# A change to a kernel

A Trainium2 kernel in raw Bass for eight cores. Each change is traced through the code before it is run; then its result is given, and at the end why.

## The inputs

From the reference program:

~~~python
D_MODEL = 2048
BATCH = 2
SEQ = 4096
DEPTH = 1
HEAD_DIM = 128
HEADS_PER_GROUP = 8
DILATED_GROUPS = ((128, 1), (512, 4), (2048, 16))
N_ATTN_GROUPS = len(DILATED_GROUPS)
ATTN_QKV = N_ATTN_GROUPS * HEADS_PER_GROUP * HEAD_DIM
ATTN_OUT = HEADS_PER_GROUP * HEAD_DIM
BLK = 128
ROPE_THETA = 500000.0
ROT_DIM = HEAD_DIM // 4
POOL_SIZES = (2, 4, 8, 16)
POOL_WIDTH = D_MODEL // 2
POOL_GROUP = POOL_WIDTH // len(POOL_SIZES)
IN_COLS = 3 * ATTN_QKV + ATTN_OUT + 2 * POOL_WIDTH + 2 * D_MODEL
NORM_EPS = 1e-6
kernel_name = "hybrid_dilated_attn_pool_gated_merge"
def setup_inputs(seed: int = 0) -> dict:
    key = jax.random.key(seed)
    ks = jax.random.split(key, 12)
    f = jnp.float32
    x = jax.random.normal(ks[0], (BATCH, SEQ, D_MODEL), f)
    norm_gain = 1.0 + 0.02 * jax.random.normal(ks[1], (D_MODEL,), f)
    w_in = jax.random.normal(ks[2], (D_MODEL, IN_COLS), f) * D_MODEL ** -0.5
    b_gates = 0.02 * jax.random.normal(ks[3], (2 * D_MODEL,), f)
    q_norm_gain = 1.0 + 0.02 * jax.random.normal(ks[4], (HEAD_DIM,), f)
    k_norm_gain = 1.0 + 0.02 * jax.random.normal(ks[5], (HEAD_DIM,), f)
    pool_maps = jax.random.normal(ks[6], (len(POOL_SIZES), POOL_GROUP, POOL_GROUP), f) * POOL_GROUP ** -0.5
    pool_scale = 1.0 + 0.1 * jax.random.normal(ks[7], (POOL_WIDTH,), f)
    w_branch_attn = jax.random.normal(ks[8], (ATTN_OUT, D_MODEL), f) * ATTN_OUT ** -0.5
    w_branch_pool = jax.random.normal(ks[9], (POOL_WIDTH, D_MODEL), f) * POOL_WIDTH ** -0.5
    w_out = jax.random.normal(ks[10], (D_MODEL, D_MODEL), f) * D_MODEL ** -0.5
    return {"x": x, "norm_gain": norm_gain, "w_in": w_in, "b_gates": b_gates,
            "q_norm_gain": q_norm_gain, "k_norm_gain": k_norm_gain,
            "pool_maps": pool_maps, "pool_scale": pool_scale,
            "w_branch_attn": w_branch_attn, "w_branch_pool": w_branch_pool, "w_out": w_out}
~~~

## The kernel

This version passes the check below. Parts that the changes do not touch are left out, as marked.

~~~python
from collections import defaultdict, namedtuple
from contextlib import ExitStack
import numpy as np
import ml_dtypes
import concourse.bass as bass
import concourse.mybir as mybir
from concourse.bass_utils import run_bass_kernel_spmd
F32 = mybir.dt.float32
BF16 = mybir.dt.bfloat16
AF = mybir.ActivationFunctionType
ALU = mybir.AluOpType
D = 2048
KC = 16
W0 = 512
SEQ = 4096
EPS = 1e-6
NHEAD = 8
SQ128 = float(np.sqrt(128.0))
BQ, BK, BV, BZA, BU, BZP, BG = 0, 24, 48, 72, 80, 88, 96
C_QG, C_KG, C_PS, C_BG, C_IC, C_GN, C_QH, C_KH = 0, 1, 2, 10, 42, 106, 122, 123
NCST = 124
# ... lines 22 to 33 left out
WROW = {k: i for i, k in enumerate(weight_rows())}
def cut(a, b, most=512):
# ... lines 36 to 40 left out
NVST, NKST = 7, 5
FIRST = 4
class Kind:
    def __init__(self, name, n, late, hl, halo, own, stat):
        self.name, self.n, self.late, self.hl = name, n, late, hl
        self.own = own
        self.halo = []
# ... lines 48 to 51 left out
        assert r in (0, 16)
        self.nh = len(self.halo)
# ... lines 54 to 63 left out
def _masks(kd):
# ... lines 65 to 76 left out
    if kd.late:
        halo = ((k < kd.hl) & (k >= kd.hl + m - 128)).astype(np.float32)
# ... lines 79 to 92 left out
KINDS = [
# ... lines 94 to 113 left out
NOUT = max(kd.n for kd in KINDS)
XCOLS = max(kd.xcols for kd in KINDS)
NTB = max(kd.ntab for kd in KINDS)
NMSK = 512 * max(len(kd.masks) for kd in KINDS)
# ... lines 118 to 124 left out
class Common:
    def __init__(self, nc):
# ... lines 127 to 129 left out
        self.cst, o = self.put(nc, "cst", o, [128, NCST + 4], F32)
# ... lines 131 to 135 left out
        self.end = up32(o)
        halo = [kd for kd in KINDS if kd.nh]
# ... lines 138 to 157 left out
def layout(nc, kd, com):
    n_, LATE, HL, NH = kd.n, kd.late, kd.hl, kd.nh
    base, limit = com.base, com.limit
    M = Bag()
    up = up32
    def one(name, off, shape, dt):
        n = int(np.prod(shape[1:])) * (2 if dt == BF16 else 4)
        assert off % 32 == 0 and off + n <= limit, (kd.name, name, off, n, limit)
        return nc.alloc_sbuf_tensor_at("s_" + kd.name + name, shape, dt, offset=base + off), up(off + n)
    def many(name, k, off, shape, dt):
        ts = []
        for i in range(k):
            t, off = one(f"{name}{i}", off, shape, dt)
            ts.append(t)
        return ts, off
    o = com.end
    M.sq, o = many("sq", 2, o, [128, 512], BF16)
    M.rr, o = many("rr", 2, o, [128, 512], F32)
    HW = 16 + n_
    o_hO = o
    M.hO, o = one("hO", o, [128, KC, HW], BF16)
    o_hL = o_hend = o
    if LATE:
        M.hL, o = one("hL", o, [128, KC, 16, LATE // 16], BF16)
    OW = com.ow
    M.w = list(com.w)
    if NH:
        t, o = many("w", 12, OW + 4096 * FIRST, [128, KC, 128], BF16)
        X = OW + 8 * 4096
    else:
        t, o = many("wl", 2, o_hend, [128, KC, 128], BF16)
        assert o <= OW
        r, o = many("w", 2, OW + 4096 * FIRST, [128, KC, 128], BF16)
        t, X = t + r, o
    M.w += t
    M.xs = list(com.xs)
    M.hR, M.acc = com.hR, com.acc
    M.sqf = [com.sqf]
    if NH:
        M.kst, o = many("kst", NKST, o, [128, 512], BF16)
        M.vst, o = many("vst", kd.nvst, o, [128, 768 if HL < 128 else 512], BF16)
        assert o + halo_rooms(kd)[1] <= com.o_hR
        offs = [0, o, o + up(2 * KC * kd.size[1]), com.o_hR, o]
        M.hT = [com.hR[:, :, 0:kd.size[0]]]
        M.hT += [one(f"hT{c}", offs[c], [128, KC, kd.size[c]], BF16)[0] for c in range(1, NH)]
        x1, off = many("xt", 8, o_hO, [128, 2 * kd.size[1]], F32)
        M.xs += x1
        M.rsb0, off = one("rsb_0", off, [128, W0], F32)
        M.erow, off = one("erow", off, [1, W0], BF16)
# ... lines 207 to 220 stand in the diff
    M.ez, o = many("ez", 2, o, [128, 512], F32)
    o_pT = X
    M.E, o = many("E", 4, o, [128, 512], BF16)
    M.Es, o = many("Es", 2, o, [128, 256], BF16)
    M.S16, o = one("S16", o, [128, n_], BF16)
    def early(o):
        M.o_msk = o
        M.msk, o = one("msk", o, [128, 512 * len(kd.masks)], BF16)
        M.o_vT = o
        M.vT, o = many("vT", 2, o, [128, VTW], BF16)
        M.tabb, o = one("tabb", o, [128, 2, kd.ntab], BF16)
        M.rotb, o = one("rotb", o, [128, kd.nx], BF16)
        M.qS, o = many("qS", 4, o, [128, n_], BF16)
        return o
    kS, vS = [None] * 3, [None] * 3
    M.kS, M.vS = kS, vS
    def keys0(o):
        kS[0], o = many("kS0", 2, o, [128, K0W], BF16)
        return o
    def values0(o):
        vS[0], o = many("v0", 2, o, [128, NV0, 128], BF16)
        return o
    def keys1(o):
        kS[1], o = many("kS1", 2, o, [128, K1W], BF16)
        return o
    def values1(o):
        vS[1], o = many("v1", 2, o, [128, 4 * NV1, 128], BF16)
        return o
    def group2(o):
        kS[2], o = many("k2", 2, o, [128, K2W], BF16)
# ... lines 251 to 264 left out
    M.aT, o = one("aT", o, [128, NHEAD, n_], BF16)
    if NH:
        need = 1024 * len(kd.masks) + 4 * VTW + 4 * kd.ntab + 2 * kd.nx + 8 * n_ + 4 * K0W + 64
        o_top = (limit - need) // 32 * 32
        assert o_top >= max(o, com.o_hR + 16384), (kd.name, o_top, o)
        o = keys0(early(o_top))
    o_end2 = o
    if not NH:
        x1, off = many("xt", 3, X, [128, 2 * kd.size[1]], F32)
        M.xs += x1
        t, off = one("sqfy", off, [128, 2 * W0], F32)
        M.sqf.append(t)
        M.rsb0, off = one("rsb_0", off, [128, W0], F32)
        M.rsb, off = many("rsb", 2, off, [128, W0], F32)
        M.erow, off = one("erow", off, [1, W0], BF16)
        assert off <= M.o_msk
    UW = M.UW = 16 + n_
    M.dT, o_d = one("dT", o_dT, [128, 8, n_], BF16)
    assert o_d + 64 <= (o_aT if NH else o_k2)
    M.u0, o = many("u0", 2, o_hL if LATE else M.o_vT, [128, UW], F32)
    M.ue, o = many("ue", 1, o, [128, UW], F32)
    assert not LATE or o <= OW
    t, o = one("ue1", M.o_vT if LATE else o, [128, UW], F32)
    M.ue.append(t)
    M.pm, o_tz = one("pmw", o, [128, KC * 128], BF16)
    M.pT, o = one("pT", o_pT, [128, 8, n_], BF16)
    M.mT, o = one("mT", o, [128, KC, n_], BF16)
    assert o <= o_dT
    M.dfix, _ = one("dfix", o_d, [128, 16], F32)
    M.xr, o = many("xr", 4, o_dT, [128, 512], F32)
    M.ob, o = many("ob", 3, o, [128, 512], F32)
# ... lines 296 to 302 stand in the diff
    out, order = [], []
    def weight(key):
        order.append(key)
        return len(order) - 1
    def span(back):
        return ([(-back, back)] if back else []) + kd.own
    if kd.nh:
        v = [weight(("b", BV + 16 + h)) for h in range(NHEAD)]
        k = [weight(("b", BK + 16 + h)) for h in range(NHEAD)]
        for cs in ([0], [1], [2], [3], [4])[0:kd.nh]:
            for what, ws in (("v", v), ("k", k)):
                for h in range(NHEAD):
                    for c in cs:
                        out.append((what, h, 2, c, 0, kd.size[c], ws[h]))
    for h in range(NHEAD):
        units = []
        for g in range(3):
            back = (128, 512, 0)[g] if kd.late else 0
            for what, blk in (("K", BK), ("V", BV), ("Q", BQ)):
                sp = kd.own if what == "Q" else span(back)
                units.append((what, g, ("b", blk + 8 * g + h), sp))
        units.append(("Z", 0, ("b", BZA + h), kd.own))
        if not kd.nh and h == 0:
# ... lines 326 to 328 left out
            for m in range(len(kd.own)):
                for (what, g, _, sp), w in zip(first, ws):
                    out.append((what, h, g, m, *sp[m], w))
        for what, g, key, sp in units:
# ... lines 333 to 339 left out
    for b in range(8):
        w = weight(("b", BZP + b))
        for m, (a, n) in enumerate(kd.own):
            out.append(("P", b, 0, m, a, n, w))
    for b in range(KC):
        for g in range(2):
            w = weight(("b", BG + 16 * g + b))
            for m, (a, n) in enumerate(kd.own):
                out.append(("G", b, g, m, a, n, w))
        w = weight(("y", b))
        for m, (a, n) in enumerate(kd.own):
            for g in range(2):
                out.append(("Y", b, g, m, a, n, w))
    for b in range(16):
        w = weight(("o", b))
        for m, (a, n) in enumerate(kd.own):
            out.append(("O", b, 0, m, a, n, w))
    return out, order
def jobs_of(kd, g, M):
    n_, NH, HL = kd.n, kd.nh, kd.hl
    C16 = n_ // 16
    hb = 1 if kd.late else 0
    out = []
    def pair(kb, vb, qa, qall, qb, mask):
        n0, n1 = qa[1], qb[1]
        mm = [(kb[0], qa[0], 0, n0), (kb[2], qb[0], n0, n1), (kb[1], qall, 256, n0 + n1)]
        pv = [(vb[1], 256, 0, n0 + n1, True, False), (vb[0], 0, 0, n0, False, n1 == 0), (vb[2], n0, n0, n1, False, True)]
        return dict(nq=n0 + n1, mask=mask, halves=2, mm=[x for x in mm if x[3]], pv=[x for x in pv if x[3]])
# ... lines 368 to 374 stand in the diff
            n0, n1 = kr(b), max(kr(b + 1), 0)
            p = b - 1 if b + hb else b
            jobs.append(pair([kb(p), kb(b), kb(b + 1)], [vb(p), vb(b), vb(b + 1)], (q(128 * b, n0), n0),
                             q(128 * b, n0 + n1), (q(128 * b + 128, n1), n1), "full" if b + hb else "cut"))
            jobs[-1]["sum"] = (lambda t, b=b, w=n0 + n1: t[:, 128 * b:128 * b + w]), (lambda t, w=n0 + n1: t[:, 0:w])
        for j in range(0, len(jobs), 2):
            js = jobs[j:j + 2]
            w = sum(x["nq"] for x in js)
            out.append((js, lambda t, j=j, w=w: t[:, 256 * j:256 * j + w], lambda t, w=w: t[:, 0:w]))
    elif g == 1:
# ... lines 385 to 391 stand in the diff
        for r in range(4):
            p = -1 if hb else 0
            jobs.append(pair([kb(r, p), kb(r, 0), kb(r, 1)], [vb(r, p), vb(r, 0), vb(r, 1)], (q(L * r, 128), 128),
                             q(L * r, 128 + n1), (q(L * r + 128, n1), n1), "full" if hb else "cut"))
            jobs[-1]["sum"] = (lambda t, r=r, w=128 + n1: t[:, r:4 * w:4]), (lambda t, w=128 + n1: t[:, 0:w])
        w = 128 + n1
        for J in range(2):
            out.append((jobs[2 * J:2 * J + 2],
                        lambda t, J=J, w=w: t[:, 0:4 * w].rearrange("p (l r) -> p r l", r=4)[:, 2 * J:2 * J + 2],
                        lambda t, w=w: t[:, 0:2 * w].rearrange("p (r l) -> p r l", r=2)))
        if L > 256:
            e = L - 256
            mm, pv = [], []
            for r in range(4):
                mm += [(kb(r, 1), q(L * r + 256, e), e * r, e), (kb(r, 2), q(L * r + 256, e), 256 + e * r, e)]
                pv += [(vb(r, 1), e * r, e * r, e, True, False), (vb(r, 2), 256 + e * r, e * r, e, False, True)]
            dv = lambda t, e=e: t[:, 1024:1024 + 4 * e].rearrange("p (l r) -> p r l", r=4)
            sv = lambda t, e=e: t[:, 0:4 * e].rearrange("p (r l) -> p r l", r=4)
# ... lines 410 to 416 stand in the diff
            for pq in range(2):
                r = 2 * bi + pq
                c = 2 * C16 * pq
                for b in range(2):
# ... lines 421 to 427 stand in the diff
            part = (lambda t, bi=bi: t[:].rearrange("p (l b r) -> p r b l", r=8, b=2)[:, 2 * bi:2 * bi + 2],
                    lambda t: t[:, 0:4 * C16].rearrange("p (r b l) -> p r b l", r=2, b=2))
            jobs.append(dict(nq=4 * C16, mask="mix", halves=2, mm=mm, pv=pv, sum=part))
        w = 8 * C16
        for J in range(2):
            out.append((jobs[2 * J:2 * J + 2],
                        lambda t, J=J: t[:].rearrange("p (l b r) -> p r b l", r=8, b=2)[:, 4 * J:4 * J + 4],
                        lambda t, w=w: t[:, 0:w].rearrange("p (r b l) -> p r b l", r=4, b=2)))
# ... lines 436 to 442 stand in the diff
            dv = lambda t, r0=r0, k=k: t[:].rearrange("p (l r) -> p r l", r=16)[:, r0:r0 + k]
            sv = lambda t, k=k: t[:, 0:C16 * k].rearrange("p (r l) -> p r l", r=k)
            part = (lambda t, dv=dv: dv(t)[0:C16]), (lambda t, sv=sv: sv(t)[0:C16])
            out.append(([dict(nq=C16 * k, mask="own", halves=1, mm=mm, pv=pv, sum=part)], dv, sv))
    return out
Job = namedtuple("Job", "u no job c0 grp first last dv sv")
class Plan:
    def __init__(self, kd, M):
        self.kd, self.M = kd, M
        raw, self.worder = stream(kd)
        nown = len(kd.own)
        self.NP = len(raw)
        self.ns1 = sum(r[0] in "vk" for r in raw)
        self.nfirst = self.ns1 if kd.nh else 7 * nown
        self.raw = {s for s, r in enumerate(raw[0:self.nfirst]) if r[3] == 0}
        self.last = {}
        begin = {}
        for s, (what, i, g, m, a, n, w) in enumerate(raw):
            if what in "KVQ":
                self.last[(what, 3 * i + g)] = s
                begin.setdefault(3 * i + g, s)
        self.u_begin = begin
        s3 = self.s3 = next(s for s, r in enumerate(raw) if r[0] == "U")
# ... lines 466 to 468 left out
        for u in range(24):
            first = 3
            if not kd.nh and u < 3:
# ... lines 472 to 484 left out
        assert [self.qk_at[s] for s in sorted(self.qk_at)] == list(range(len(self.jobs)))
# ... lines 486 to 579 left out
        self.scn = {}
# ... lines 581 to 584 left out
        at = lambda what: [q for q, p in enumerate(self.pieces) if p.what == what]
# ... lines 586 to 598 left out
    def xpos(self, c, j):
        if self.kd.nh:
# ... lines 601 to 605 left out
class Sems:
    def __init__(self, nc, es):
        def sem(name):
            return es.enter_context(nc.semaphore("s_" + name))
        def ring(name, k):
            return [sem(f"{name}{i}") for i in range(k)]
        self.x, self.w = ring("x_landed", 16), ring("w_landed", 16)
        self.cst, self.msk, self.tab, self.pm = sem("cst_landed"), sem("msk_landed"), ring("tab_landed", 2), sem("pm_landed")
        self.ks, self.vs = ring("k_spilled", NKST), ring("v_spilled", NVST)
        self.lk, self.lv = ring("halo_k_landed", 2), ring("halo_v_landed", 2)
        self.tv = [ring(f"v{g}_turned", 2) for g in range(3)]
        self.xr, self.ob = ring("xr_landed", 4), ring("out_written", 3)
        self.ones, self.con, self.clr, self.vz = sem("ones_set"), sem("consts_made"), sem("pads_cleared"), sem("vst_cleared")
        self.ga, self.gd = sem("gain_act"), sem("gain_dve")
        self.sqx, self.acc, self.stat = sem("x_squared"), sem("x_summed"), sem("x_sum_spread")
        self.rsl, self.rs, self.sc, self.late, self.halo = (
            sem("rms_log"), sem("rms_made"), sem("x_scaled"), sem("late_copied"), sem("pool_halo_set"))
        self.mm, self.hs, self.qk, self.pv, self.mp = (
            sem("projected"), sem("head_summed"), sem("scored"), sem("weighted"), sem("mapped"))
        self.bank = ring("bank_empty", 8)
        self.sq, self.rr, self.rope, self.mk, self.es = sem("squared"), sem("rnorm_made"), sem("rope_step"), sem("masked"), sem("halves_added")
        self.sm, self.rd, self.dn = sem("job_summed"), sem("sums_rounded"), sem("den_summed")
        self.z, self.fe, self.fn, self.aT = sem("gate_step"), sem("den_inverted"), sem("num_divided"), sem("head_done")
        self.pl, self.dT, self.tz, self.mT = sem("pool_step"), sem("pooled"), sem("pool_gate_made"), sem("merged")
def pe_program(t, K):
    kd, M, P, s, ps = K.kd, K.M, K.P, K.s, K.ps
    NH, nown = kd.nh, len(kd.own)
    have_w, have_x = set(), set()
    def x_ready(c, kc):
        if (c, kc) not in have_x:
            have_x.add((c, kc))
            t.wait_ge(s.sc, P.scn[(c, kc)])
    def raw_ready(kc):
        if ("raw", kc) not in have_x:
            have_x.add(("raw", kc))
# ... lines 641 to 665 left out
            t.matmul(ps[b][:, 0:n], lhsT=M.ones[:], rhs=sq, start=True, stop=True).then_inc(s.hs, 1)
    def scores(j):
        J = P.jobs[j]
        h, g = J.u // 3, J.u % 3
        b, use = P.qk[j]
        if use:
            t.wait_ge(s.bank[b], use)
        need = max(P.ropes[("K", J.u)], P.ropes[("Q", J.u)])
        if g == 2 and NH:
# ... lines 675 to 684 stand in the diff
        J = P.jobs[j]
        h, g = J.u // 3, J.u % 3
        E = M.E[j % 4]
        if J.first:
            b, use = P.nu[J.grp]
            if use:
                t.wait_ge(s.bank[b], use)
        t.wait_ge(s.tv[g][h % 2], 16 * (h // 2 + 1))
# ... lines 693 to 695 left out
        pv = J.job["pv"]
        for k, (vap, e1, cc, n, st, sp) in enumerate(pv):
            v = vap(M.vS[g][h % 2])
            ins = t.matmul(ps[P.nu[J.grp][0]][:, J.c0 + cc:J.c0 + cc + n], lhsT=v, rhs=E[0:v.shape[0], e1:e1 + n], start=st, stop=sp)
            if k == len(pv) - 1:
                ins.then_inc(s.pv, 1)
    def den_sum(h, m):
        b, use = P.de[(h, m)]
        a, n = kd.own[m]
# ... lines 705 to 707 left out
    def pool_map(q):
        p = P.pieces[q]
        b, use = P.map[q]
        t0, n = kd.own[p.m]
# ... lines 712 to 725 left out
    def ready(q):
# ... lines 727 to 732 left out
        if p.what == "U" and p.a == 0 and p.i == 0:
            t.wait_ge(s.halo, 1)
# ... lines 735 to 740 left out
        if p.what == "O" and p.i == 0:
            t.wait_ge(s.mT, nown * (KC - 1) + p.m + 1)
        if p.a < 0 and "late" not in have_x:
            have_x.add("late")
            t.wait_ge(s.late, 16 + 4 * (NH - 1))
    def project(q, kc):
# ... lines 747 to 753 left out
        elif p.what in "vk":
            x_ready(p.m, kc)
            rhs = M.hT[p.m][:, kc, :]
        elif p.what in "KVQZ":
# ... lines 758 to 766 left out
        elif p.what in "PG":
# ... lines 768 to 773 left out
        ins = t.matmul(ps[p.bank][:, 0:n], lhsT=lhs, rhs=rhs, start=kc == 0, stop=kc == steps - 1)
        if kc == steps - 1:
            ins.then_inc(s.mm, 1)
# ... lines 777 to 816 left out
def act_program(e, K):
    kd, M, P, s, ps = K.kd, K.M, K.P, K.s, K.ps
    NH, nown, n_ = kd.nh, len(kd.own), kd.n
    late = kd.late
# ... lines 821 to 834 left out
    def rms(c):
# ... lines 836 to 839 left out
        if c > 2:
            e.wait_ge(s.sc, P.scn[(c - 2, KC - 1)])
# ... lines 842 to 850 left out
    def square_head(q):
# ... lines 852 to 855 left out
        e.wait_ge(s.mm, q + 1)
        e.activation(out=M.sq[i % 2][:, 0:p.n], in_=ps[p.bank][:, 0:p.n], func=AF.Square).then_inc(s.sq, 1)
    def rnorm(q):
# ... lines 859 to 861 left out
        rr = M.rr[i % 2]
# ... lines 863 to 869 left out
        e.activation(out=rr[:, 0:n], in_=rr[:, 0:n], func=AF.Exp, scale=-0.5).then_inc(s.rr, 1)
    def halo_values(q):
# ... lines 872 to 875 left out
        if v >= kd.nvst:
            e.wait_ge(s.vs[v % kd.nvst], 16 * (v // kd.nvst))
        e.wait_ge(s.mm, q + 1)
        dst, src = K.halo_view(p)
        e.copy(out=dst(M.vst[v % kd.nvst]), in_=src(ps[p.bank][:, 0:p.n])).then_inc(s.bank[p.bank], 1)
    def spill(q):
# ... lines 882 to 884 left out
        r0, r1 = kd.halo[p.m]
        if p.what == "k":
            k = P.kno[q]
            c = kd.hl * r0
            e.dma_start(out=K.k2d[p.i, :, c:c + p.n], in_=M.kst[k % NKST][:, 0:p.n]).then_inc(s.ks[k % NKST], 16)
        else:
            v = P.vno[q]
            e.dma_start(out=K.v2d[p.i, :, 128 * r0:128 * r1],
                        in_=M.vst[v % kd.nvst][:, 0:128 * (r1 - r0)]).then_inc(s.vs[v % kd.nvst], 16)
    def values(q):
        p = P.pieces[q]
        u = 3 * p.i + p.g
        if u == 0 and p.m == 0:
            e.wait_ge(s.clr, 2)
# ... lines 899 to 901 left out
        e.wait_ge(s.mm, q + 1)
        dst, src = K.value_view(p)
        e.copy(out=dst(M.vT[u % 2]), in_=src(ps[p.bank][:, 0:p.n])).then_inc(s.bank[p.bank], 1)
    def gate(q):
# ... lines 906 to 912 left out
        e.wait_ge(s.mm, q + 1)
# ... lines 914 to 919 left out
    def exps(j):
        J = P.jobs[j]
# ... lines 922 to 928 left out
    def take_first(j):
        J = P.jobs[j]
        if J.u >= 3:
            e.wait_ge(s.aT, J.u // 3)
        e.wait_ge(s.pv, j + 1)
        b = P.nu[J.grp][0]
        e.copy(out=J.dv(M.NUM), in_=J.sv(ps[b])).then_inc(s.bank[b], 1)
    def invert(h, m):
        a, n = kd.own[m]
        b, use = P.de[(h, m)]
        e.wait_ge(s.dn, nown * h + m + 1)
# ... lines 940 to 942 left out
    def pool_input(q):
# ... lines 944 to 951 left out
        e.wait_ge(s.mm, q + 1)
        e.copy(out=M.u0[p.i % 2][:, p.a:p.a + p.n], in_=ps[p.bank][:, 0:p.n]).then_inc(s.bank[p.bank], 1)
    def pool_gate(q):
# ... lines 955 to 961 left out
        e.wait_ge(s.mm, q + 1)
        e.activation(out=M.tz[z % 2][:, 0:p.n], in_=ps[p.bank][:, 0:p.n], func=AF.Tanh, scale=0.5).then_inc(s.tz, 1)
    def merge_gate(q):
        nonlocal ng
        p = P.pieces[q]
        if ng >= M.NTG:
            o = P.pieces[P.gat[ng - M.NTG]]
            e.wait_ge(s.mT, o.i * nown + o.m + 1)
        e.wait_ge(s.mm, q + 1)
        col = KC * p.g + p.i
        e.activation(out=M.tg[ng % M.NTG][:, 0:p.n], in_=ps[p.bank][:, 0:p.n], func=AF.Tanh,
                     bias=M.halfb[:, col:col + 1], scale=0.5).then_inc(s.bank[p.bank], 1)
# ... lines 974 to 1005 left out
def dve_program(v, K):
    kd, M, P, s, ps = K.kd, K.M, K.P, K.s, K.ps
    NH, nown, n_ = kd.nh, len(kd.own), kd.n
    late = kd.late
    nclr = npl = nes = 0
# ... lines 1011 to 1024 left out
    def scale_x(c, kc):
        m, pt = kd.size[c], kd.pitch[c]
        xv = M.xs[P.xpos(c, kc // 2)][:, pt * (kc % 2):pt * (kc % 2) + m]
        if kc == 0:
            v.wait_ge(s.rs, c + 1)
            if NH and c < NH and c >= 3:
                done = (0,) if c == 3 else (1, 2)
                v.wait_ge(s.mm, 1 + max(q for q, p in enumerate(P.pieces) if p.what in "vk" and p.m in done))
                v.wait_ge(s.late, 16 if c == 3 else 24)
            if NH and c == NH:
                v.wait_ge(s.late, 16)
                v.wait_ge(s.sc, P.scn[(2, KC - 1)])
                v.wait_ge(s.bank[P.pieces[NHEAD - 1].bank], P.pieces[NHEAD - 1].use + 1)
        if c < NH:
            dst = M.hT[c][:, kc, :]
        else:
            a = kd.own[c - NH][0]
            dst = M.hO[:, kc, 16 + a:16 + a + m]
        v.scalar_tensor_tensor(out=dst, in0=xv, scalar=M.gsc[:, kc:kc + 1], in1=K.rms_tile(c)[:, 0:m], op0=ALU.mult,
                               op1=ALU.mult).then_inc(s.sc, 1)
    def late_raw(k):
        r0, r1 = kd.halo[0]
# ... lines 1047 to 1051 left out
        v.tensor_tensor(out=M.hL[:, k, r0:r1, :], in0=cutv(M.hT[0][:, k, :]), in1=cutv(M.rsb0[:, 0:kd.size[0]]),
                        op=ALU.mult).then_inc(s.late, 1)
    def late_copy(c):
        r0, r1 = kd.halo[c]
        v.wait_ge(s.sc, P.scn[(c, KC - 1)])
        for k in range(0, KC, 4):
            src = M.hT[c][:, k:k + 4].rearrange("p k (r l) -> p k r l", l=kd.hl)[:, :, :, kd.hl - 32:kd.hl]
            v.tensor_copy(out=M.hL[:, k:k + 4, r0:r1, :], in_=src).then_inc(s.late, 1)
    def raw_values(q):
        p = P.pieces[q]
        n = p.n
        v.wait_ge(s.clr, K.nclr0)
        v.wait_ge(s.rs, 1)
        v.wait_ge(s.mm, q + 1)
        dst, src = K.value_view(p)
        v.tensor_tensor(out=dst(M.vT[(3 * p.i + p.g) % 2]), in0=src(ps[p.bank][:, 0:n]), in1=src(M.rsb0[:, 0:n]),
                        op=ALU.mult).then_inc(s.bank[p.bank], 1)
    def halo_values(q):
# ... lines 1070 to 1074 left out
        if no >= kd.nvst:
            v.wait_ge(s.vs[no % kd.nvst], 16 * (no // kd.nvst))
        v.wait_ge(s.rs, 1)
        v.wait_ge(s.mm, q + 1)
        dst, src = K.halo_view(p)
        v.tensor_tensor(out=dst(M.vst[no % kd.nvst]), in0=src(ps[p.bank][:, 0:n]), in1=src(M.rsb0[:, 0:n]),
                        op=ALU.mult).then_inc(s.bank[p.bank], 1)
    def normed(q):
# ... lines 1083 to 1085 left out
        fit = lambda ap: ap
        if p.what == "k":
            no = P.kno[q]
            if no >= NKST:
                v.wait_ge(s.ks[no % NKST], 16 * (no // NKST))
            dst, col = M.kst[no % NKST][:, 0:n], C_KH
        else:
            u = 3 * p.i + p.g
            if u == 0:
                v.wait_ge(s.clr, K.nclr0)
            if p.m == 0:
                o = u - 4 if p.what == "Q" else u - 6
                if o >= 0:
                    v.wait_ge(s.qk, P.unit_jobs[o])
            if p.what == "K":
                col = C_KH if p.g == 2 else C_KG
                back = (128, 512, 0)[p.g] if late else 0
# ... lines 1103 to 1109 stand in the diff
            else:
                col = C_QH if p.g == 2 else C_QG
                r = (1, 4, 16)[p.g]
                dst = M.qS[u % 4][:, p.a:p.a + n]
# ... lines 1114 to 1119 stand in the diff
                               op1=ALU.mult).then_inc(s.bank[p.bank], 1)
    def rope(key):
        nonlocal rope_no
        if key[0] == "H":
            h, part = key[1] // kd.hp, key[1] % kd.hp
            hi, w = 1, 16 * kd.hl
            a, b = w * part // kd.hp, w * (part + 1) // kd.hp
            st, n, t0 = M.kS[2][h % 2][:, a:b], b - a, 2 * n_ + a
            v.wait_ge(s.lk[h % 2], 16 * (h // 2 + 1))
        else:
            what, u = key
            g, h = u % 3, u // 3
            hi = g // 2
            back = (128, 512, 0)[g] if late else 0
            if what == "K":
                o0 = 16 * kd.hl if g == 2 else back
                st, n, t0 = M.kS[g][h % 2][:, o0 - back:o0 + n_], back + n_, 0 if g == 2 else late - back
            else:
                st, n, t0 = M.qS[u % 4][:, 0:n_], n_, (late, kd.nx, n_)[g]
            for q in P.tensor[key]:
                b, full = P.freed(q)
                v.wait_ge(s.bank[b], full)
        p = 64 * hi
        if rope_no:
            v.wait_ge(s.rope, rope_no)
        v.wait_ge(s.tab[hi], 16)
        tc = lambda p0, p1: M.tabb[p0:p1, 0, t0:t0 + n]
        ts = lambda p0, p1: M.tabb[p0:p1, 1, t0:t0 + n]
        v.tensor_tensor(out=M.rotb[p:p + 32, 0:n], in0=st[p + 32:p + 64], in1=ts(p + 32, p + 64),
                        op=ALU.mult).then_inc(s.rope, 1)
        v.tensor_tensor(out=M.rotb[p + 32:p + 64, 0:n], in0=st[p:p + 32], in1=ts(p, p + 32),
                        op=ALU.mult).then_inc(s.rope, 1)
        v.wait_ge(s.rope, rope_no + 2)
        v.tensor_tensor(out=st[p:p + 64], in0=st[p:p + 64], in1=tc(p, p + 64), op=ALU.mult).then_inc(s.rope, 1)
# ... lines 1154 to 1156 left out
        assert rope_no == P.ropes[key]
    def masks(j):
        nonlocal nes
        J = P.jobs[j]
        b, use = P.qk[j]
        view = K.job_view(J)
        if j == 0:
            v.wait_ge(s.msk, 16)
        mo = K.mask_at[J.job["mask"]]
        E = M.E[j % 4]
        v.wait_ge(s.bank[b], use + 1)
        v.tensor_tensor(out=view(E), in0=view(E), in1=view(M.msk[:, mo:mo + 512]), op=ALU.mult).then_inc(s.mk, 1)
        nq, g, h = J.job["nq"], J.u % 3, J.u // 3
        dst, src = J.job["sum"]
        v.wait_ge(s.mk, j + 1)
        if g == 0:
            if h:
                v.wait_ge(s.fn, h)
            v.tensor_tensor(out=dst(M.DEN), in0=E[:, 256:256 + nq], in1=E[:, 0:nq], op=ALU.add).then_inc(s.sm, 1)
# ... lines 1176 to 1183 left out
        v.tensor_tensor(out=dst(M.DEN), in0=src(Es), in1=dst(M.DEN), op=ALU.add).then_inc(s.sm, 1)
    def round_sum(h):
        v.wait_ge(s.sm, P.unit_jobs[3 * h + 2])
        if h:
            v.wait_ge(s.dn, nown * h)
        v.tensor_copy(out=M.S16[:], in_=M.DEN[:]).then_inc(s.rd, 1)
    def take(j):
        J = P.jobs[j]
# ... lines 1192 to 1196 left out
        v.tensor_tensor(out=J.dv(M.NUM), in0=J.sv(ps[b]), in1=J.dv(M.NUM), op=ALU.add).then_inc(s.bank[b], 1)
    def gate(q):
# ... lines 1199 to 1203 left out
        v.tensor_tensor(out=M.sz[:, p.a:p.a + p.n], in0=ps[p.bank][:, 0:p.n], in1=M.ez[zi % 2][:, 0:p.n],
                        op=ALU.mult).then_inc(s.bank[p.bank], 1)
    def finish(h):
# ... lines 1207 to 1209 left out
        v.wait_ge(s.fe, nown * (h + 1))
        v.tensor_tensor(out=M.NUM[:], in0=M.NUM[:], in1=M.DEN[:], op=ALU.mult).then_inc(s.fn, 1)
# ... lines 1212 to 1215 left out
        v.tensor_tensor(out=M.aT[:, h, :], in0=M.NUM[:], in1=M.sz[:], op=ALU.mult).then_inc(s.aT, 1)
    def pool_block(q):
# ... lines 1218 to 1232 left out
        for step in range(gq + 1):
            lo = 2 * sh - 1
# ... lines 1235 to 1242 left out
        v.scalar_tensor_tensor(out=M.dT[:, blk, :], in0=cur[:, 16:UW], scalar=1.0 / ksz, in1=M.u0[blk % 2][:, 16:UW],
                               op0=ALU.mult, op1=ALU.subtract).then_inc(s.pl, 1)
        v.tensor_tensor(out=M.dfix[:], in0=cur[:, 16:32], in1=M.cst[:, C_IC + 16 * gq:C_IC + 16 * gq + 16],
                        op=ALU.mult).then_inc(s.pl, 1)
# ... lines 1247 to 1250 left out
    def pool_out(q):
# ... lines 1252 to 1257 left out
        v.scalar_tensor_tensor(out=tz, in0=tz, scalar=1.0, in1=ps[p.bank][:, 0:n], op0=ALU.add,
                               op1=ALU.mult).then_inc(s.bank[p.bank], 1)
        v.wait_ge(s.bank[p.bank], p.use + 1)
        v.wait_ge(s.mp, z + 1)
        v.scalar_tensor_tensor(out=M.pT[:, p.i, t0:t0 + n], in0=ps[b][:, 0:n], scalar=M.pshalf[:, p.i:p.i + 1], in1=tz,
                               op0=ALU.mult, op1=ALU.mult).then_inc(s.bank[b], 1)
    def merge(q):
# ... lines 1265 to 1267 left out
        tg = [M.tg[k % M.NTG][:, 0:n] for k in gates]
        b, full = P.freed(P.gat[gates[p.g]])
        v.wait_ge(s.bank[b], full)
        v.wait_ge(s.mm, q + 1)
        v.scalar_tensor_tensor(out=tg[p.g], in0=tg[p.g], scalar=1.0, in1=ps[p.bank][:, 0:n], op0=ALU.add,
                               op1=ALU.mult).then_inc(s.bank[p.bank], 1)
        if p.g:
# ... lines 1275 to 1277 left out
            v.tensor_tensor(out=M.mT[:, p.i, a:a + n], in0=tg[0], in1=tg[1], op=ALU.add).then_inc(s.mT, 1)
    def output(q):
# ... lines 1280 to 1284 left out
        v.wait_ge(s.mm, q + 1)
        v.scalar_tensor_tensor(out=M.ob[k % 3][:, 0:p.n], in0=ps[p.bank][:, 0:p.n], scalar=0.5, in1=M.xr[k % 4][:, 0:p.n],
                               op0=ALU.mult, op1=ALU.add).then_inc(s.bank[p.bank], 1)
    def clear(k):
        x, lo, hi = K.pads[k]
        v.memset(x[:, lo:hi], 0.0).then_inc(s.clr, 1)
    for q in range(P.NP + 1):
# ... lines 1292 to 1309 left out
        if NH and q == P.last_sc:
            v.wait_ge(s.sc, P.scn[(P.chunks - 1, KC - 1)])
            for k in range(K.nclr0):
                clear(k)
# ... lines 1314 to 1318 left out
            gate(q - 1)
        elif w == "U" and q - 1 == P.pool_pieces[P.pieces[q - 1].i][-1]:
            pool_block(q - 1)
        elif w == "P":
            pool_out(q - 1)
        elif w == "Y":
            merge(q - 1)
        elif w == "O":
            output(q - 1)
# ... lines 1328 to 1338 stand in the diff
                v.wait_ge(s.ks[k], P.ks_end[k])
            for k in range(kd.nvst):
                v.wait_ge(s.vs[k], P.vs_end[k])
            for k in range(K.nclr0, K.nclr):
                clear(k)
        for key in P.rope_at.get(q, ()):
            rope(key)
def pool_program(g, K):
    kd, M, P, s = K.kd, K.M, K.P, K.s
    NH = kd.nh
    if NH and kd.hl < 128:
        for k in range(kd.nvst):
            g.memset(M.vst[k][:], 0.0).then_inc(s.vz, 1)
    for k, key in enumerate(P.worder):
        if k < FIRST:
            continue
        sl = P.wslot(k)
        if not NH and k == 7:
# ... lines 1357 to 1362 stand in the diff
            o = k - 8 if k >= P.first16 + 8 else k - 16
            g.wait_ge(s.mm, P.wlast[o] + 1)
        g.dma_start(out=M.w[sl].rearrange("p k n -> p (k n)"), in_=K.wst[WROW[key]]).then_inc(s.w[sl], 16)
        if k == P.first16 + 12:
            if NH:
                g.wait_ge(s.late, 16 + 4 * (NH - 1))
                g.wait_ge(s.sc, len(P.scn))
                g.tensor_copy(out=M.hO[:, :, 0:16], in_=M.hL[:, :, :, kd.late // 16 - 1]).then_inc(s.halo, 1)
            else:
                g.memset(M.hO[:, :, 0:16], 0.0).then_inc(s.halo, 1)
# ... lines 1373 to 1378 left out
def sp_program(e, K):
    kd, M, P, s = K.kd, K.M, K.P, K.s
    NH, nown, n_ = kd.nh, len(kd.own), kd.n
    def load_x(c, j):
# ... lines 1383 to 1385 left out
        if P.xval[(c, j)] > 16:
# ... lines 1387 to 1391 left out
            if (o[0], 0) in P.scn:
                e.wait_ge(s.sc, P.scn[(o[0], 2 * o[1] + 1)])
# ... lines 1394 to 1410 left out
    def halo_back(h):
        if h >= 2:
            e.wait_ge(s.pv, P.unit_jobs[3 * h - 4])
        e.dma_start(out=M.kS[2][h % 2][:, 0:16 * kd.hl], in_=K.k2d[h, :, 0:16 * kd.hl]).then_inc(s.lk[h % 2], 16)
# ... lines 1415 to 1422 left out
    e.wait_ge(s.sc, len(P.scn))
    tables()
    if NH:
        e.wait_ge(s.mm, P.ns1)
        for k in range(NKST):
            e.wait_ge(s.ks[k], P.ks_end[k])
        for k in range(kd.nvst):
            e.wait_ge(s.vs[k], P.vs_end[k])
# ... lines 1431 to 1450 left out
    last = 16 * nown
    for k in range(last):
        eb, m = k // nown, k % nown
        t0, n = kd.own[m]
# ... lines 1455 to 1461 left out
class Kernel:
    def __init__(self, nc, kd, T, ps, s, com):
        self.kd, self.ps, self.s = kd, ps, s
        M = self.M = layout(nc, kd, com)
        M.cst, M.pshalf, M.halfb, M.gsc, M.ones, M.onesf = com.cst, com.pshalf, com.halfb, com.gsc, com.ones, com.onesf
        self.P = Plan(kd, M)
        self.xc, self.wst, self.pm_d, self.msk_d, self.tabb_d, self.out_d, self.k2d, self.v2d = (
            T[k] for k in ("xc", "wst", "pm", "msk", "tabb", "out", "k2d", "v2d"))
        self.mask_at = {k: 512 * i for i, k in enumerate(kd.masks)}
        K0W, K1W, K2W = M.kw
        pads = [(x, 0, M.VTW) for x in M.vT] + [(x, (128 if kd.late else 0) + kd.n, K0W) for x in M.kS[0]]
        early = 0 if kd.nh else 1
        pads += [(x, kd.nx, K1W) for x in M.kS[1][0:early]]
        self.pads = [x for x in pads if x[1] < x[2]]
        self.nclr0 = len(self.pads)
# ... lines 1477 to 1482 stand in the diff
        M = self.M
        if 2 * self.kd.size[c] <= W0:
            return [M.sqf[0][:, 0:W0], M.sqf[0][:, W0:2 * W0]]
        return M.sqf
    def add_no(self, c, j):
        return 8 * c + j
    def rms_tile(self, c):
        return self.M.rsb[(c - 1) % 2] if c else self.M.rsb0
    def halo_view(self, p):
        hl = self.kd.hl
        r0, r1 = self.kd.halo[p.m]
        w = 128 * (r1 - r0)
# ... lines 1495 to 1498 left out
    def value_view(self, p):
        kd, M = self.kd, self.M
        a, n, g = p.a, p.n, p.g
        back = (128, 512, 0)[g] if kd.late else 0
# ... lines 1503 to 1507 left out
        r = 4 if g == 1 else (8 if kd.nh else 16)
        wd = 128 * M.NV1 if g == 1 else 128
# ... lines 1510 to 1514 left out
    def job_view(self, J):
# ... lines 1516 to 1520 left out
        rows = self.kd.n // 16
        return lambda t: t[0:rows, 0:nq]
def build_program():
    nc = bass.Bass("TRN2", target_bir_lowering=False)
    T = {}
    T["kind"] = nc.dram_tensor("kind", [1, 1], mybir.dt.int32, kind="ExternalInput").ap()
    T["xc"] = nc.dram_tensor("xc", [128, XCOLS], F32, kind="ExternalInput").ap()
    T["wst"] = nc.dram_tensor("wst", [len(WROW), 128, KC * 128], F32, kind="ExternalInput").ap()
    T["wf"] = nc.dram_tensor("wf", [FIRST, 128, KC * 128], F32, kind="ExternalInput").ap()
    T["pm"] = nc.dram_tensor("pm", [128, KC * 128], F32, kind="ExternalInput").ap()
    T["cst"] = nc.dram_tensor("cst", [128, NCST], F32, kind="ExternalInput").ap()
    T["msk"] = nc.dram_tensor("msk", [128, NMSK], BF16, kind="ExternalInput").ap()
    T["tabb"] = nc.dram_tensor("tabb", [128, 2, NTB], BF16, kind="ExternalInput").ap()
    T["out"] = nc.dram_tensor("out", [16, 128, NOUT], F32, kind="ExternalOutput").ap()
    T["k2d"] = nc.dram_tensor("k2d", [NHEAD, 128, 2048], BF16, kind="Internal").ap()
    T["v2d"] = nc.dram_tensor("v2d", [NHEAD, 128, 2048], BF16, kind="Internal").ap()
    with ExitStack() as es:
        s = Sems(nc, es)
        ps = [es.enter_context(nc.psum_tensor(f"ps{i}", [128, 512], F32)) for i in range(8)]
# ... lines 1540 to 1549 left out
        with nc.Block() as block:
# ... lines 1551 to 1554 left out
            def _(e):
                e.dma_start(out=com.cst[:, 0:NCST], in_=T["cst"]).then_inc(s.cst, 16)
                r = e.value_load(T["kind"][0:1, 0:1])
                e.wait_ge(s.con, 3)
                for j in range(8):
# ... lines 1560 to 1562 left out
                    dst = com.acc if j == 0 else (com.sqfx, com.sqf)[j % 2]
                    if j > 2:
                        e.wait_ge(s.acc, j - 2)
                    e.activation(out=dst[:], in_=com.xs[j][:], func=AF.Square).then_inc(s.sqx, 1)
                choose(e, act_program, r)
            @block.vector
            def _(v):
# ... lines 1570 to 1572 left out
                v.wait_ge(s.cst, 16)
                v.tensor_scalar_mul(out=com.gsc[:], in0=com.cst[:, C_GN:C_GN + 16], scalar1=float(np.sqrt(D))).then_inc(s.con, 1)
                v.tensor_scalar_mul(out=com.pshalf[:], in0=com.cst[:, C_PS:C_PS + 8], scalar1=0.5).then_inc(s.con, 1)
                v.tensor_scalar_mul(out=com.halfb[:], in0=com.cst[:, C_BG:C_BG + 32], scalar1=0.5).then_inc(s.con, 1)
# ... lines 1577 to 1592 left out
            def _(g):
                r = g.value_load(T["kind"][0:1, 0:1])
                for k in range(FIRST):
                    if k < 3:
                        g.wait_ge(s.x[(2, 6, 7)[k]], 16)
                    g.dma_start(out=com.w[k][:].rearrange("p k n -> p (k n)"), in_=T["wf"][k]).then_inc(s.w[k], 16)
                choose(g, pool_program, r)
            @block.sync
            def _(e):
                for j in range(8):
                    e.dma_start(out=com.xs[j][:], in_=T["xc"][:, 2 * W0 * j:2 * W0 * j + 2 * W0]).then_inc(s.x[j], 16)
# ... lines 1604 to 1638 left out
def _unpack_core(out, core):
    b, k = CORES[core]
    n = KINDS[k].n
    return b, STARTS[core % 4], out[:, :, 0:n].reshape(D, n).T
def kernel(x, norm_gain, w_in, b_gates, q_norm_gain, k_norm_gain, pool_maps, pool_scale,
# ... lines 1644 to 1651 left out
    pm = np.ascontiguousarray(pmaps.reshape(4, 2, 128, 256).transpose(2, 0, 1, 3).reshape(128, KC * 128))
    bf = ml_dtypes.bfloat16
    in_maps = []
    for core in range(8):
        b, k = CORES[core]
        kd = KINDS[k]
        start, n = STARTS[core % 4], kd.n
        own = start + np.arange(n)
        toks = []
        for r0, r1 in kd.halo:
            toks.append((start - 16 * kd.hl + 16 * np.arange(kd.hl)[None, :] + np.arange(r0, r1)[:, None]).reshape(-1))
        nh = len(toks)
        toks += [own[a:a + m] for a, m in kd.own]
        xc = np.zeros((128, XCOLS), np.float32)
        for i, t in enumerate(toks):
            p = kd.pitch[i]
# ... lines 1668 to 1676 stand in the diff
        for i, m in enumerate(kd.masks.values()):
            msk[:, 512 * i:512 * i + 512] = m
        cst = np.zeros((128, NCST), np.float32)
        cst[:, C_QG] = f(q_norm_gain)[PERM]
        cst[:, C_KG] = f(k_norm_gain)[PERM]
        cst[:, C_QH] = f(q_norm_gain)[PERM2]
        cst[:, C_KH] = f(k_norm_gain)[PERM2]
        cst[:, C_PS:C_PS + 8] = f(pool_scale).reshape(8, 128).T
        cst[:, C_BG:C_BG + 32] = f(b_gates).reshape(32, 128).T
        ic = np.zeros((4, 16), np.float32)
        for gq in range(4):
            kk = 2 ** (gq + 1)
            ic[gq] = 1.0 / np.minimum(np.arange(16) + 1, kk) if start == 0 else 1.0 / kk
        cst[:, C_IC:C_IC + 64] = ic.reshape(1, 64)
        cst[:, C_GN:C_GN + 16] = f(norm_gain).reshape(16, 128).T
        wf = np.ascontiguousarray(wst[[WROW[key] for key in stream(kd)[1][0:FIRST]]])
        in_maps.append({"kind": np.full((1, 1), k, np.int32), "xc": xc, "wst": wst, "wf": wf, "pm": pm, "cst": cst,
                        "msk": msk.astype(bf), "tabb": tabb.astype(bf)})
    res = run_bass_kernel_spmd(nc, in_maps, core_ids=list(range(8)))
    out = np.zeros((2, SEQ, D), np.float32)
    for core in range(8):
        b, s, o = _unpack_core(res.results[core]["out"], core)
        out[b, s:s + len(o)] = o
    return out
~~~

## The check

Each version is built for the chip and then run in the instruction-level simulator with its race detector on. The run must end, and the outputs must be finite and agree with the reference within bounds. A version can fail by a data race, a semaphore race, a deadlock, NaN or inf, wrong values, a read of memory that it has not written, or a refusal by the build. The simulator fills memory that was never written with NaN and refuses most reads of bytes that still belong to an earlier tile. The race detector takes semaphore waits and drains, with what follows from them, as order. Queue order serves between TensorE's matmuls and transposes, except in the row-tile case below; on another engine it does not order a compute instruction's write after an earlier compute instruction's read, whatever the distance. It also counts as data races, when nothing orders them, two engines on one PSUM bank and 32-partition quadrant, reads included; two matmuls from different row tiles of one tiling mode into one bank and quadrant; and two Pool instructions in which different Q7 cores both read or both write the same 16 partitions, the cores being counted from each operand's start partition. A wait on an engine's compute instruction covers its earlier compute instructions. Most reads of SBUF or PSUM bytes last written under another tensor's name are refused, padding included.

## Change 1, to the kernel above

~~~diff
--- before.py
+++ after.py
@@ -207,14 +207,14 @@
         assert off <= o_hend
         M.rsb, o = many("rsb", 2, com.o_acc_end, [128, W0], F32)
         assert o <= com.top, (kd.name, o, com.top)
-    K2W = 16 * HL + (1024 if NH else n_)
+    K2W = 16 * HL + (1024 if NH else 2048)
     NV2 = (16 if NH else 0) + (8 if NH else 16)
     NV0 = M.NV0 = -(-n_ // 128) + (1 if LATE else 0)
     NV1 = M.NV1 = -(-(kd.nx // 4) // 128)
     VTW = M.VTW = max(128 * NV0, 512 * NV1, 128 * (NV2 - (16 if NH else 0)))
     K0W, K1W = 128 * NV0, 512 * NV1
     M.kw = (K0W, K1W, K2W)
-    o = X
+    o = o_x = X
     M.NUM, o = one("NUM", o, [128, n_], F32)
     M.DEN, o = one("DEN", o, [128, n_], F32)
     M.sz, o = one("sz", o, [128, n_], F32)
@@ -296,7 +296,10 @@
     omax = max(m for _, m in kd.own)
     M.NTG = 2 * len(kd.own) + 1
     M.tz, o = many("tz", 2, o_tz if NH else o_k2, [128, omax], F32)
-    M.tg, o = many("tg", M.NTG, o if NH else o_end2, [128, omax], F32)
+    M.tg, o = many("tg", M.NTG if NH else M.NTG - 1, o if NH else o_end2, [128, omax], F32)
+    if not NH:
+        t, o = one("tgx", o_x - up(4 * omax), [128, omax], F32)
+        M.tg.append(t)
     return M
 Piece = namedtuple("Piece", "what i g m a n w bank use")
 def stream(kd):
@@ -368,7 +371,7 @@
     if g == 0:
         kb = lambda b: lambda ks: ks[:, 128 * (b + hb):128 * (b + hb) + 128]
         kr = lambda b: min(128, n_ - 128 * b)
-        vb = lambda b: lambda vs: vs[0:kr(b) if b >= 0 else 128, b + hb, :]
+        vb = lambda b: lambda vs: vs[:, b + hb, :]
         q = lambda lo, n: lambda qs: qs[:, lo:lo + n]
         jobs = []
         for b in range(0, -(-n_ // 128), 2):
@@ -385,7 +388,7 @@
         L = n_ // 4
         kb = lambda r, b: lambda ks: ks[:, 512 * (b + hb) + r:512 * (b + hb) + 512:4]
         kr = lambda b: min(128, L - 128 * b)
-        vb = lambda r, b: lambda vs: vs[0:kr(b) if b >= 0 else 128, M.NV1 * r + b + hb, :]
+        vb = lambda r, b: lambda vs: vs[:, M.NV1 * r + b + hb, :]
         n1 = kr(1)
         q = lambda lo, n: lambda qs: qs[:, lo:lo + n]
         jobs = []
@@ -410,7 +413,7 @@
             out.append(([dict(nq=4 * e, mask="mix", halves=2, mm=mm, pv=pv, sum=(dv, sv))], dv, sv))
     elif NH:
         o0 = 16 * HL
-        qp = lambda qs: qs[:].rearrange("p (b r l) -> p r b l", b=2, r=8)
+        qp = lambda qs: qs[:].rearrange("p (r b l) -> p r b l", b=2, r=8)
         jobs = []
         for bi in range(4):
             mm, pv = [], []
@@ -421,7 +424,7 @@
                     rw = r + 8 * b
                     mm.append((lambda ks, rw=rw: ks[:, HL * rw:HL * rw + 128], lambda qs, r=r, b=b: qp(qs)[:, r, b, :],
                                c + C16 * b, C16))
-                mm.append((lambda ks, r=r: ks[:, o0 + r:o0 + 1024:8], lambda qs, r=r: qp(qs)[:, r], 256 + c, 2 * C16))
+                mm.append((lambda ks, r=r: ks[:, o0 + r:o0 + 1024:8], lambda qs, r=r: qs[:, 2 * C16 * r:2 * C16 * (r + 1)], 256 + c, 2 * C16))
                 pv.append((lambda vs, r=r: vs[0:2 * C16, 16 + r, :], 256 + c, c, 2 * C16, True, False))
                 for b in range(2):
                     pv.append((lambda vs, rw=r + 8 * b: vs[0:HL, rw, :], c + C16 * b, c + C16 * b, C16, False, b == 1))
@@ -436,7 +439,7 @@
     else:
         for r0 in range(0, 16, 6):
             rs = range(r0, min(16, r0 + 6))
-            mm = [(lambda ks, r=r: ks[:, r:n_:16], lambda qs, r=r: qs[:, C16 * r:C16 * r + C16], C16 * (r - r0), C16)
+            mm = [(lambda ks, r=r: ks[:, r:2048:16], lambda qs, r=r: qs[:, C16 * r:C16 * r + C16], C16 * (r - r0), C16)
                   for r in rs]
             pv = [(lambda vs, r=r: vs[0:C16, r, :], C16 * (r - r0), C16 * (r - r0), C16, True, True) for r in rs]
             k = len(rs)
@@ -675,10 +678,9 @@
             need = max(need, P.ropes[("H", kd.hp * h + kd.hp - 1)])
         t.wait_ge(s.rope, need)
         ks, qs = M.kS[g][h % 2], M.qS[J.u % 4]
-        rows = 128 if J.job["halves"] == 2 else kd.n // 16
         mm = J.job["mm"]
         for k, (kap, qap, e0, n) in enumerate(mm):
-            ins = t.matmul(ps[b][0:rows, e0:e0 + n], lhsT=kap(ks), rhs=qap(qs), start=True, stop=True)
+            ins = t.matmul(ps[b][:, e0:e0 + n], lhsT=kap(ks), rhs=qap(qs), start=True, stop=True)
             if k == len(mm) - 1:
                 ins.then_inc(s.qk, 1)
     def weighted(j):
@@ -1103,7 +1105,7 @@
                 o0 = 16 * kd.hl if p.g == 2 else back
                 dst = M.kS[p.g][p.i % 2][:, o0 + p.a:o0 + p.a + n]
                 if p.g and p.i < 2:
-                    v.wait_ge(s.clr, K.nclr if NH or p.i else K.nclr0)
+                    v.wait_ge(s.clr, K.nclr if NH or p.i or p.g == 2 else K.nclr0)
                 if p.a < 0:
                     fit = lambda ap: ap.rearrange("p (r l) -> p l r", r=16)
                     dst = dst.rearrange("p (l r) -> p l r", r=16)
@@ -1114,6 +1116,9 @@
                 if r > 1:
                     dst = M.qS[u % 4][:].rearrange("p (r l) -> p r l", r=r)[:, :, p.a // r:(p.a + n) // r]
                     fit = lambda ap: ap.rearrange("p (l r) -> p r l", r=r)
+                if NH and r == 16:
+                    dst = M.qS[u % 4][:].rearrange("p (r b l) -> p r b l", r=8, b=2)[:, :, :, p.a // 16:(p.a + n) // 16]
+                    fit = lambda ap: ap.rearrange("p (l b r) -> p r b l", b=2, r=8)
         v.wait_ge(s.rr, i + 1)
         v.scalar_tensor_tensor(out=dst, in0=fit(ps[p.bank][:, 0:n]), scalar=M.cst[:, col:col + 1],
                                in1=fit(M.rr[i % 2][:, 0:n]), op0=ALU.mult,
@@ -1328,11 +1333,6 @@
         if NH and 1 <= q <= 8:
             late_raw(2 * q - 2)
             late_raw(2 * q - 1)
-        if not NH and q == 10:
-            v.wait_ge(s.mm, 7)
-            v.wait_ge(s.clr, K.nclr0)
-            for k in range(K.nclr0, K.nclr):
-                clear(k)
         if NH and q == P.ns1 + 6:
             v.wait_ge(s.mm, P.ns1)
             for k in range(NKST):
@@ -1357,6 +1357,10 @@
             for x, lo, hi in K.pads[0:K.nclr0]:
                 g.memset(x[:, lo:hi], 0.0).then_inc(s.clr, 1)
             g.wait_ge(s.x[P.xpos(1, 7)], P.xval[(1, 7)])
+        if not NH and k == 12:
+            g.wait_ge(s.sc, len(P.scn))
+            for x, lo, hi in K.pads[K.nclr0:]:
+                g.memset(x[:, lo:hi], 0.0).then_inc(s.clr, 1)
         if NH and k == 18:
             g.wait_ge(s.x[P.xpos(P.chunks - 1, 7)], P.xval[(P.chunks - 1, 7)])
         if k >= P.first16 + 8 or (NH and k >= 16):
@@ -1477,6 +1481,8 @@
         pads = [(x, kd.nx, K1W) for x in M.kS[1][early:]]
         if kd.nh:
             pads += [(x, 16 * kd.hl + kd.n, K2W) for x in M.kS[2]]
+        else:
+            pads += [(x, kd.n, K2W) for x in M.kS[2]]
         self.pads += [x for x in pads if x[1] < x[2]]
         self.nclr = len(self.pads)
     def square_tiles(self, c):
@@ -1668,9 +1674,11 @@
             v = xc[:, kd.xoff[i]:kd.xoff[i] + KC * p].reshape(128, KC, p)
             v[:, :, 0:len(t)] = x[b, t].reshape(len(t), KC, 128).transpose(2, 1, 0)
         perm = lambda k: own.reshape(-1, k).T.reshape(-1)
+        res = own.reshape(-1, 16).T
+        res = (res.reshape(2, 8, -1).transpose(1, 0, 2) if nh else res).reshape(-1)
         halo = np.concatenate(toks[0:nh]) if nh else own[0:0]
         tabb = np.zeros((128, 2, NTB), np.float32)
-        for i, pos in enumerate(((start - kd.late + np.arange(kd.late), own, perm(4)), (own, perm(16), halo))):
+        for i, pos in enumerate(((start - kd.late + np.arange(kd.late), own, perm(4)), (own, res, halo))):
             pos = np.concatenate(pos)
             tabb[64 * i:64 * i + 64, :, 0:len(pos)] = _table(pos)
         msk = np.zeros((128, NMSK), np.float32)
~~~

### Trace

1. Hunks in order.
 - K2W: without halo, 2048 instead of n_; `o_x` names X.
 - `tg`: without halo, one buffer fewer at o_end2, plus `tgx` at `o_x - up(4 * omax)`.
 - `vb`, groups 0 and 1: all 128 rows of the value blocks.
 - `qp` and the group 2 halo jobs: query order (r b l).
 - Own group 2 keys: `r:2048:16`.
 - `scores`: all 128 PSUM rows.
 - `normed`: K of group 2 now waits for `K.nclr`; a new four-axis query view.
 - DVE clear at q == 10 removed; Pool clear at k == 12 added.
 - Pads list: kS[2] tails without halo.
 - Host: `res` order in the rotary table.

2. Value rows. `vs[:, b + hb, :]` multiplies E rows beyond the owned keys. In group 0 the scores already filled 128 rows, and keys past n_ come later than every query of the block. Are the values finite there? The pads include `(x, 0, M.VTW) for x in M.vT`, so vT is cleared whole and later holds finite projections. The mask formulas and turning DMAs are left out; nothing printed speaks against this hunk.

3. Query order with halo. Token = 16l + 8b + r. The write `"p (l b r) -> p r b l"` goes into `(r b l)`. The score operand `qs[:, 2 * C16 * r:2 * C16 * (r + 1)]` is then r's two halves, b = 0 first, matching PSUM column c + C16*b. On the host, reshape(16, l) -> (2, 8, l) -> transpose(1, 0, 2) is again r, b, l, and `rope` reads it at t0 = n_. The values agree.

 The new STT has three free axes on its source: r step 1, b step 8, l step 16, and these do not merge. The printed `take` uses such views in a tensor_tensor. The Trainium skill names three 3-D patterns for s3s3d3_tt and does not say what the scalar form takes. A refusal stays possible but unsupported.

4. Own group 2 scores. `ks[:, r:2048:16]` is 128 columns, so 128 output rows. Columns n_..2047 come from the new pad `(x, kd.n, K2W)`. The E view reads only `t[0:rows, 0:nq]` with rows = n/16, so the extra rows are never used. What matters is that the pad is written before PE reads it, hence the new wait in `normed`.

5. Sizes for the no-halo kind. `range(0, 16, 6)` puts 6 residues of C16 columns in one bank, so C16 <= 85. The tail job for `L > 256` exists for n_ above 1024, which needs three own chunks of at most 512. The KINDS lines are left out; nown = 3 is taken as likely.

6. Weight ring without halo. M.w has 4 + 2 + 2 = 8 slots. Pool waits only `if k >= P.first16 + 8 or (NH and k >= 16)`, so first16 must be 0 here, or slots would be refilled unguarded. From k = 8 on Pool waits `mm >= wlast[k - 8] + 1`. Before it reaches k = 12 it has loaded k = 11, which waits for wlast[3].

 The first part of the stream runs `for m in range(len(kd.own))` outside and the seven first units inside (`nfirst = 7 * nown`). Weight 3 is therefore last used by piece 7*(nown - 1) + 3, which is 17 for nown = 3. Pool passes k = 11 only at mm >= 18.

7. New Pool block at k == 12: `g.wait_ge(s.sc, len(P.scn))`, then memsets with `then_inc(s.clr, 1)`. So clr reaches nclr only after mm >= 18 and after every chunk has been scaled by DVE.

8. Who waits for nclr? `if p.g and p.i < 2: v.wait_ge(s.clr, K.nclr if NH or p.i or p.g == 2 else K.nclr0)`. There is no condition on m. For head 0, K of group 2 previously waited for nclr0, which Pool sets around k = 7. Now it waits for the late clear. Which piece is it? The units are appended K0 V0 Q0 K1 V1 Q1 K2 V2 Q2 Z, and seven come first. The line that picks `first` is left out; taking the leading seven in order makes K2 of chunk 0 piece 6.

9. Run by hand, with K2 as piece 6.
 - PE projects pieces 0 to 6; DVE handles 0 to 5.
 - DVE reaches normed(6) and stops at clr >= nclr. DVE is a strict FIFO, so nothing behind it runs.
 - Pool needs mm >= 18, so pieces 7 to 17 must be projected. Of these, 7, 9, 10, 12, 13, 14, 16 and 17 are K or Q, each of whose banks is freed by the STT in `normed` on DVE. With piece 6 that is nine unfreed banks, and there are eight in PSUM, some serving head sums.
 - PE therefore stops at `bank_empty`, mm never reaches 18, Pool never reaches k = 12, and clr never rises.

 The scaling closes a second cycle if any `scale_x` of a later chunk stands behind normed(6) on DVE: `s.sc` then cannot reach its total. With two chunks the bank count would not bind, but this second cycle probably would, since only 11 x tiles serve 16 pair loads.

10. Did the removed DVE block break the cycle earlier? It waited for `s.mm, 7` at q == 10 and cleared from DVE itself, and head 0 asked only for nclr0. So no wait of head 0's first pieces depended on it. The cycle is new.

11. `tgx`. Without halo `r, o = many("w", 2, OW + 4096 * FIRST, ...)` and `X = o`: the last weight slot ends exactly at X (16*128*2 = 4096 bytes, no slack). `tgx` at X - 4*omax lies in the tail of M.w[7]. In the gate phase the ring still turns over all eight slots, while ACT writes `M.tg[ng % M.NTG]` at ng = 6, 13 and so on. Nothing orders that write against the weight DMA into slot 7; Pool waits only for the projection of weight k - 8. This is a second fault: a race, or a read of bytes written under another name. It comes in the merge, long after head 0.

12. Is the Pool memset itself safe against raw chunk 0 reads? Coming after mm >= 18 and all of sc it would be well ordered, so the lateness that harms is also what protects it.

13. Weighing. The first thing met should be the cycle DVE (clr) -> Pool (k = 12, mm >= 18 and all of sc) -> PE (banks, scaled x) -> DVE, on every schedule, provided head 0's K2 is among the seven first units as the order suggests. If it is not, the `tgx` overlap with weight slot 7 would be reported as a race. A refusal of the three-axis STT is a smaller possibility. The forecast is a deadlock.

Verdict before the run: it deadlocks (chance of passing: 5 in 100).

### Result

The version was refused by the build.

~~~text
AssertionError: scalar_tensor_tensor: in0 lowers to [[512, 128], [1, 8], [8, 2], [16, 30]], which has 3 free dimensions of more than one element; the compiler back end takes at most two besides the partition dimension (contiguous dimensions merge: slice or rearrange the operand so that they do, or issue one scalar_tensor_tensor per outer index) (the compiler back end: "ScalarTensorTensor instruction requires 2D or 3D inputs")
  line 1597, in _: choose(v, dve_program, r)
  line 1551, in choose: program(eng, kinds[2])
  line 1322, in dve_program: normed(o)
  line 1123, in normed: v.scalar_tensor_tensor(out=dst, in0=fit(ps[p.bank][:, 0:n]), scalar=M.cst[:, col:col + 1],
~~~

## Trying a fix

Step 3 raised this refusal: `[1, 8]`, `[8, 2]`, `[16, 30]` are its r, b, l at line 1123, three free dimensions against two. One instruction per b is needed, with the bank increment on the last only. The faults of steps 9 and 11 are mended too.

~~~diff
--- before.py
+++ after.py
@@ -299,5 +299,5 @@
     M.tg, o = many("tg", M.NTG if NH else M.NTG - 1, o if NH else o_end2, [128, omax], F32)
     if not NH:
-        t, o = one("tgx", o_x - up(4 * omax), [128, omax], F32)
+        t, o = one("tgx", o_k2 + 2 * up(4 * omax), [128, omax], F32)
         M.tg.append(t)
     return M
@@ -678,4 +678,6 @@
             need = max(need, P.ropes[("H", kd.hp * h + kd.hp - 1)])
         t.wait_ge(s.rope, need)
+        if not NH and J.u == 2:
+            t.wait_ge(s.clr, K.nclr)
         ks, qs = M.kS[g][h % 2], M.qS[J.u % 4]
         mm = J.job["mm"]
@@ -1106,5 +1108,5 @@
                 dst = M.kS[p.g][p.i % 2][:, o0 + p.a:o0 + p.a + n]
                 if p.g and p.i < 2:
-                    v.wait_ge(s.clr, K.nclr if NH or p.i or p.g == 2 else K.nclr0)
+                    v.wait_ge(s.clr, K.nclr if NH or p.i else K.nclr0)
                 if p.a < 0:
                     fit = lambda ap: ap.rearrange("p (r l) -> p l r", r=16)
@@ -1121,7 +1123,11 @@
                     fit = lambda ap: ap.rearrange("p (l b r) -> p r b l", b=2, r=8)
         v.wait_ge(s.rr, i + 1)
-        v.scalar_tensor_tensor(out=dst, in0=fit(ps[p.bank][:, 0:n]), scalar=M.cst[:, col:col + 1],
-                               in1=fit(M.rr[i % 2][:, 0:n]), op0=ALU.mult,
-                               op1=ALU.mult).then_inc(s.bank[p.bank], 1)
+        parts = [(dst, fit(ps[p.bank][:, 0:n]), fit(M.rr[i % 2][:, 0:n]))]
+        if NH and p.what == "Q" and p.g == 2:
+            parts = [tuple(ap[:, :, b, :] for ap in parts[0]) for b in range(2)]
+        for to, x0, x1 in parts:
+            ins = v.scalar_tensor_tensor(out=to, in0=x0, scalar=M.cst[:, col:col + 1], in1=x1, op0=ALU.mult,
+                                         op1=ALU.mult)
+        ins.then_inc(s.bank[p.bank], 1)
     def rope(key):
         nonlocal rope_no
~~~

Each half has two free dimensions, and one increment keeps the bank counts. Head 0's group 2 keys ask for `K.nclr0` again; PE waits for `K.nclr` before their scores, likely past piece 20, so Pool's `mm` 18 is reachable. `tgx` follows the two `tz` tiles, likely in key bytes dead since head 7's scores. The left-out placement of `o_k2`, the grown tiles and the full value rows remain risks, yet passing looks more likely than not. Chance of passing: 66 in 100.

The patched version passed the check.

The run confirms that the build accepts one instruction per b and that one bank increment for both serves. The patch cures the refusal and keeps the (r b l) order; each such query piece takes one instruction more. "The faults of steps 9 and 11": step 9's cycle is unproven, since it guesses at left-out lines. Step 11's overlap in bytes is printed, but whether slot 7 is still filled in the gate phase turns on `P.wslot`, which is left out. That the bytes behind `o_k2` are free for `tgx` rests on left-out lines too; the run found no fault there. None of these hunks was tested alone, and the patched version was not run on a chip.

## Why change 1 failed

By the message, each tensor input of a scalar_tensor_tensor may keep two free dimensions of more than one element once neighbours have merged. They merge only where the outer step equals the inner step times its count. Before the change the group 2 queries used `"p (l r) -> p r l"` with r = 16, two free axes, and so passed. The destination is no obstacle now either, since its r and b merge.

On a chip. The build refuses this version, so no program exists and nothing reaches a chip.

The trace in hindsight. Step 3 found the three axes and saw that they do not merge. It then leaned on the `take` views in a tensor_tensor, another instruction, and left a refusal "possible but unsupported". The two `fit` rearrangements in `normed` that the change keeps have two free axes each, so no printed scalar_tensor_tensor operand there was precedent for a third.

Steps 9 and 13 are false as a forecast: the build refused the version before any wait was run. Step 8 reads the wait rightly and only supposes that K2 is piece 6; step 10's "The cycle is new" rests on the same supposition. The bank cycle also needs nown = 3, and the scaling cycle a later chunk's `scale_x` behind that piece; the printed lines establish none of this. The patched version takes that wait off head 0's group 2 keys, so its pass does not show that the cycle existed. Step 13 named the K2 condition itself, yet it put the deadlock first and called the refusal "a smaller possibility".

Step 11's `tgx` overlap with the last weight slot follows from the printed offsets, and was not run. That it is a fault, as the step says, also needs slot 7 to be in use in the gate phase, which the printed lines do not show. The patched version moves `tgx` to `o_k2 + 2 * up(4 * omax)`, behind the two `tz` tiles.

To carry over. When a change rearranges an operand of scalar_tensor_tensor, write out each operand's step and count pairs, merge neighbours where outer step equals inner step times count, and check that at most two free dimensions remain. A three-axis view on a tensor_tensor does not show that the scalar form accepts it.
